# A change to a kernel

A Trainium2 kernel in raw Bass. Each change is traced through the code before it is run; then its result is given, and at the end why.

## The inputs

From the reference program:

~~~python
D_MODEL = 1024
BATCH = 1
SEQ = 256
DEPTH = 2
HEAD_DIM = 64
EPS = 1e-6
SWA_Q_HEADS = 8
SWA_KV_HEADS = 2
SWA_GROUP = SWA_Q_HEADS // SWA_KV_HEADS
WINDOW = 128
BLOCK = 128
SWA_WIDTH = SWA_Q_HEADS * HEAD_DIM
KV_WIDTH = SWA_KV_HEADS * HEAD_DIM
SSM_WIDTH = D_MODEL // 2
SSM_GROUP_CH = 16
SSM_GROUPS = SSM_WIDTH // SSM_GROUP_CH
SSM_STATE = 64
DT_MIN = 0.001
DT_MAX = 0.1
EVEN_IN = SWA_WIDTH + 2 * KV_WIDTH + SSM_WIDTH
EVEN_MIX = SWA_WIDTH + SSM_WIDTH
SB_HEADS = D_MODEL // HEAD_DIM
SB_WIDTH = SB_HEADS * HEAD_DIM
SB_BLOCK = 128
D_FF = -(-8 * D_MODEL // (3 * 256)) * 256
N_EVEN = (DEPTH + 1) // 2
N_ODD = DEPTH // 2
DEPTH_2 = 1
M_HEADS = 4
M_HEAD_DIM = 128
M_WIDTH = M_HEADS * M_HEAD_DIM
CONV_W = 4
CHUNK = 128
A_HEADS = 8
A_HEAD_DIM = 64
A_WIDTH = A_HEADS * A_HEAD_DIM
DIL_PATTERNS = ((128, 1), (512, 4), (2048, 16))
N_BUCKETS = 32
MAX_DISTANCE = 2048
MIX_WIDTH = M_WIDTH + A_WIDTH
IN_COLS = 3 * M_WIDTH + 2 * M_HEADS + 3 * A_WIDTH
PEER_HEADS = 8
def setup_inputs(seed=0):
    out = dict(first_inputs(seed))
    for name, value in second_inputs(seed + 1).items():
        if name != "x":
            out[name + "_2"] = value
    return out
def setup_inputs(seed=0):
    import zlib
    import numpy as np
    out = dict(_drawn_inputs(seed))
    spreads = {}
    factors = {'even_norm': 7.186,
     'q_norm': 8.0,
     'k_norm': 8.0,
     'sinks': 4.777,
     'ssm_a_re': 8.0,
     'ssm_b_re': 3.072,
     'ssm_b_im': 3.118,
     'ssm_c_re': 3.052,
     'ssm_c_im': 3.043,
     'ssm_b_glu': 8.0,
     'odd_norm': 4.078,
     'norm1_g_2': 4.67,
     'conv_b_2': 6.433,
     'ig_b_2': 200.0,
     'mh_norm_g_2': 8.0,
     'skip_m_2': 8.0,
     'qn_g_2': 8.0,
     'kn_g_2': 8.0,
     'norm2_g_2': 8.0,
     'w_query_2': 5.814,
     'sub_keys1_2': 5.986,
     'sub_keys2_2': 5.9,
     'expert_u_2': 6.449,
     'expert_v_2': 5.792}
    for name, (base, spread) in spreads.items():
        noise = np.random.default_rng([zlib.crc32(name.encode()), seed]).standard_normal(out[name].shape)
        drawn = base * np.exp(spread * noise) if base else spread * noise
        out[name] = __import__('jax').numpy.asarray(drawn.astype(out[name].dtype))
    for name, factor in factors.items():
        out[name] = (out[name] * factor).astype(out[name].dtype)
    return out
~~~

## The kernel

This version passes the check below. Parts that the changes do not touch are left out, as marked.

~~~python
from contextlib import ExitStack
import numpy as np
import concourse.bass as bass
from concourse import mybir
P = 128
D = 1024
T = 256
NT = T // P
KC = D // P
RING = 3
UNROLL = 2 * RING
FC = 2816 // P
HD = 64
SG = 16
NH = 8
MH = 4
# ... lines 17 to 19 left out
NE1 = 128
HALF = NE1 // 2
# ... lines 22 to 33 left out
C2 = TWO_PI - C1
ROUND = 12582912.0
PI_LO = 3.1415925
# ... lines 37 to 48 stand in the diff
def strip_names():
    names = []
    def mlp(n):
# ... lines 52 to 62 left out
        names += [("odd", "q", j), ("odd", "k", j)]
    names += [("odd", "out", j) for j in range(8)]
    mlp("mlp1")
# ... lines 66 to 72 stand in the diff
STRIPS = strip_names()
AT = {name: n for n, name in enumerate(STRIPS)}
NS = len(STRIPS)
CONST = {}
PARAM = {}
def _columns(table, widths):
    at = 0
# ... lines 80 to 83 left out
N_CONST = _columns(CONST, [
    ("ident", P), ("ones", P), ("head_sel", P), ("all_sel", MH * MH), ("neg_tri", P), ("neg_ones", P), ("iota", P),
    ("window_mask", 3 * P), ("strict_mask", 3 * P), ("causal_mask", 3 * P), ("dilated_mask", 3 * P),
    ("dilated_count", 3 * P), ("head_row", MH * P), ("eps", 1), ("tokens", 0)])
N_PARAM = _columns(PARAM, [
    ("even_norm", KC), ("mlp0_norm", KC), ("odd_norm", KC), ("mlp1_norm", KC), ("mix_norm", KC),
    ("peer_norm", KC), ("q_norm", 1), ("k_norm", 1), ("sinks", NH), ("a_re", SG), ("a_im", SG),
    ("log_dt", SG), ("ssm_d", 4), ("b_glu", 4), ("conv_w", 16), ("conv_b", 4), ("ig_b", 1),
    ("fg_b", 1), ("mh_norm", MH), ("skip", MH), ("qn", 4), ("kn", 4)])
def build(nc, A, out):
    with ExitStack() as ctx:
# ... lines 95 to 104 left out
        hT_hi = sb("hT_hi", [P, KC, T], F32R)
        hT_lo = sb("hT_lo", [P, KC, T], F32R)
# ... lines 107 to 117 left out
        ps = ctx.enter_context(nc.psum_tensor("ps", [P, 8, 512], F32))
        def k(name, a=0, b=None):
            lo, hi = CONST[name]
            return const[:, lo + a:(hi if b is None else lo + b)]
        def prm(name, a=0, b=None):
            lo, hi = PARAM[name]
            return param[:, lo + a:(hi if b is None else lo + b)]
# ... lines 125 to 141 left out
        e_qk = L(5, T)
        e_v = L(NT, P)
# ... lines 144 to 157 left out
        L.at = e_mark
        e_h = L(4, 2, T)
        e_S = L(NH, 3 * P)
        e_PT = L(NH, 3 * P)
        e_sm = L(6, 2 * NH)
        e_y = L(4, T)
        e_mixT = L(KC, T)
# ... lines 165 to 183 left out
        m_sz = L(4, T)
        m_vm = L(NT, 512)
        m_va = L(NT, 512)
        m_qk = L(8, T)
        m_pT_at = L.at
        m_sq = L(8, T)
        m_rt = L(8, T)
        m_PT = Lay(m_pT_at)(NH, 3 * P)
        m_S = L(NH, 3 * P)
        m_bias = L(NH, T)
# ... lines 194 to 200 left out
        m_hm = Lay(m_d_at)(MH, T)
        m_s = L(MH, 3 * P)
        m_em = L(MH, T)
        m_dn = L(MH, T)
        m_sm = L(6, 2 * NH)
        m_mixT = L(KC, T)
# ... lines 207 to 239 left out
        mix_high = sem("mix_high")
        mix_low = sem("mix_low")
        a_ready = sem("a_ready")
        a_high = sem("a_high")
        evac = sem("evac")
# ... lines 245 to 253 left out
        rt_used = sem("rt_used")
        rt_ready = sem("rt_ready")
        score_done = sem("score_done")
        score_out = sem("score_out")
# ... lines 258 to 261 left out
        pT_out = sem("pT_out")
        pv_done = sem("pv_done")
        pv_out = sem("pv_out")
# ... lines 265 to 291 left out
        qkm_out = sem("qkm_out")
# ... lines 293 to 299 left out
        den_abs = sem("den_abs")
# ... lines 301 to 303 left out
        hm_used = sem("hm_used")
# ... lines 305 to 323 left out
        class Chain:
            def __init__(self, eng, s):
                self.eng, self.s, self.n = eng, s, 0
            def add(self, ins):
                self.n += 1
                ins.then_inc(self.s, 1)
            def wait(self):
                self.eng.wait_ge(self.s, self.n)
            def link(self, ins):
                self.add(ins)
                self.wait()
# ... lines 335 to 345 left out
        def small_wait(eng, name):
            eng.wait_ge(small_in[SMALL.index(name)], 16 * SMALL_N[name])
# ... lines 348 to 363 left out
        def _(pe):
            def split(n, i=None):
                pe.wait_ge(low_ready, n + 1 if i is None else UNROLL * i + (n + 1))
                return w_hi[:, n % RING, :], w_lo[:, n % RING, :]
# ... lines 368 to 381 left out
            nproj = [0]
            def proj_bank():
                m = nproj[0]
                nproj[0] += 1
                if m >= 2:
                    pe.wait_ge(evac, m - 1)
                return 4 + m % 2
            def proj_fm(name, fresh=None):
                w = split(AT[name])
                strip_fm(ps[:, proj_bank(), 0:T], w, fresh)
# ... lines 392 to 400 left out
            def proj_tm_pair(name, g, fresh=None):
                b = proj_bank()
                for half in range(2):
                    w = split(AT[name + (2 * g + half,)])
                    for a in range(NT):
                        for c in range(4):
                            input_ready(fresh, 4 * half + c)
                            cols, tok = slice(c * T, (c + 1) * T), slice(a * P, (a + 1) * P)
                            mm = mm3(ps[:, b, a * T:(a + 1) * T], hT_hi[:, 4 * half + c, tok],
                                     hT_lo[:, 4 * half + c, tok], w[0][:, cols], w[1][:, cols],
# ... lines 411 to 413 left out
            def norm(i):
                for a in range(NT):
                    pe.wait_ge(diag_ready, NT * i + a + 1)
                    for c in range(KC):
# ... lines 418 to 422 left out
            def rows(w, hi, lo, first, last):
                for a in range(NT):
                    for b in range(2):
                        tok, cols = slice(a * P, (a + 1) * P), slice(b * 512, (b + 1) * 512)
                        mm = mm3(ps[:, 2 * a + b, :], hi[:, tok], lo[:, tok], w[0][:, cols],
                                 w[1][:, cols], first, last, skip_group_check=True)
# ... lines 429 to 439 stand in the diff
                                   start=(c == 0), stop=(c == chunks - 1))
                mm.then_inc(sq_summed, 1)
            def head_spread(rows, table, chunks, bank):
                table = table.rearrange("p a b -> p (a b)")
                for n, c in enumerate(chunks):
# ... lines 445 to 462 stand in the diff
                        pe.wait_ge(pT_out, NH * t + n - 3)
                    for b in range(3):
# ... lines 465 to 477 stand in the diff
                    mm = pe.matmul(o[:, P:T], v[:, 1, vc:vc + HD], pT[:, n, T:3 * P], start=False,
                                   stop=True, skip_group_check=True)
                    if n % 2:
                        mm.then_inc(pv_done, 1)
            def even():
                for j in range(4):
                    proj_fm(("even", "u", j), None if j else 0)
                proj_fm(("even", "k", 0))
                for j in range(4):
                    proj_fm(("even", "q", j))
# ... lines 488 to 490 left out
                small_wait(pe, "ssm")
                pe.wait_ge(rs_ready, 1)
                head_spread(e_rt, e_rt[:, 1:5, :], range(5), 1)
                def bu(c):
                    if c >= 2:
                        pe.wait_ge(bu_used, c - 1)
                    lo = 32 * (c % 4)
                    for part in range(2):
                        mm = pe.matmul(ps[:, 6 + c % 2, part * T:(part + 1) * T],
                                       e_B[lo:lo + 32, part, c // 4, :], e_uT[lo:lo + 32, c // 4, :],
                                       start=True, stop=True)
                    mm.then_inc(bu_done, 1)
                def y(c):
# ... lines 504 to 506 left out
                    lo = 32 * (c % 4)
                    for part in range(2):
                        mm = pe.matmul(ps[lo:lo + 32, 4 + (c // 4) % 2, 0:T], e_CW[:, part, c, :],
                                       e_h[:, c % 4, part, :], start=(part == 0),
                                       stop=(part == 1), skip_group_check=True)
                    mm.then_inc(y_done, 1)
# ... lines 513 to 519 stand in the diff
                    if c == 0:
                        pe.wait_ge(evac, nproj[0])
                    y(c)
# ... lines 523 to 529 stand in the diff
                        out_rows(0, "even", [c - 10])
                pe.wait_ge(y_low, 4)
                for s in range(2):
                    w = split(AT[("even", "glu", s)])
                    for j in range(2):
                        for c in range(4):
                            cols = slice(c * T + j * P, c * T + (j + 1) * P)
                            mm = mm3(ps[:, 4 + s, j * T:(j + 1) * T], w[0][:, cols], w[1][:, cols],
                                     hT_hi[:, 4 + c, :], hT_lo[:, 4 + c, :], c == 0, c == 3)
                    mm.then_inc(strip_done, 1)
                out_rows(0, "even", range(4, 8))
            def mlp(n, name):
                base = AT[(name, "gate", 0)]
                def gate_up(strip, bank, i=None, fresh=None):
                    for part in range(2):
                        strip_fm(ps[:, bank + 2 * part, 0:T], split(strip + part, i),
                                 None if part else fresh)
                def down(strip, c, i=None):
                    w = split(strip, i)
# ... lines 549 to 563 left out
            def odd():
                for g in range(4):
                    proj_tm_pair(("odd", "v"), g, None if g else 2)
                def z(j):
                    pe.wait_ge(evac, nproj[0])
                    if j >= 2:
                        pe.wait_ge(w_masked, j - 1)
                    for h in (2 * j, 2 * j + 1):
                        lo = HD * (h % 2)
# ... lines 573 to 611 left out
            def mix():
# ... lines 613 to 623 left out
                small_wait(pe, "mix")
# ... lines 625 to 630 left out
                for n in ("qa", "ka"):
                    for j in range(4):
                        proj_fm(("mix", n, j))
                for g in range(2):
                    proj_tm_pair(("mix", "va"), g)
                    if g == 0:
                        pe.wait_ge(sq_ready, 2)
                        head_sums(m_sq, 8, 6)
# ... lines 639 to 654 stand in the diff
                        pe.wait_ge(rt_used, 3)
                    if h >= 2:
                        pe.wait_ge(s_ready, h - 1)
                    pe.matmul(ps[:, b, 0:T], m_km[:, h, 0:P], m_qm[:, h, :], start=True, stop=True)
                    pe.matmul(ps[:, b, T:3 * P], m_km[:, h, P:T], m_qm[:, h, P:T], start=True,
                              stop=True).then_inc(st_done, 1)
# ... lines 661 to 691 stand in the diff
                def key_scores(s):
                    pe.wait_ge(evac, first + s + 1)
                    if s >= 2:
# ... lines 695 to 701 left out
                for s in range(2 * PH):
                    proj_fm(("peer", "q", s), None if s else 5)
# ... lines 704 to 706 left out
                pe.wait_ge(evac, nproj[0])
                base = AT[("peer", "u", 0)]
                def up(e, i=None):
                    w = split(base + e, i)
# ... lines 711 to 769 left out
            small_wait(pe, "const")
# ... lines 771 to 776 left out
        def _(sc):
# ... lines 778 to 784 left out
            nproj = [0]
            split = [0]
            def high(n, i=None):
# ... lines 788 to 793 left out
                sc.activation(w_hi[:, n % RING, :], ring[:, n % RING, :], ACT.Copy).then_inc(high_ready, 1)
            def high_to(n):
                for m in range(split[0], min(n + 1, n_strips)):
                    high(m)
                split[0] = max(split[0], n + 1)
            def mix_split(i, mixT, js):
                for j in js:
                    sc.activation(hT_hi[:, j, :], mixT[:, j, :], ACT.Copy).then_inc(mix_high, 1)
            def norm(i):
                if i == 0:
                    small_wait(sc, "x")
                    small_wait(sc, "const")
                    small_wait(sc, "param")
# ... lines 807 to 821 left out
                for c in range(KC // 2):
                    sc.wait_ge(turned, 4 * i + c + 1)
                    for cc in range(2):
                        ins = sc.activation(hT_hi[:, 2 * c + cc, :], ps[:, norm_bank(i, c), cc * T:(cc + 1) * T],
                                            ACT.Copy, scale=prm(NORMS[i], 2 * c + cc, 2 * c + cc + 1))
                    ins.then_inc(hT_high, 1)
                high_to(first + RING - 1)
            def out_of(name, dst, src=None, func=ACT.Copy, width=T, **kw):
                high_to(AT[name] + RING - 1)
                sc.wait_ge(strip_done, AT[name] + 1)
                b = 4 + nproj[0] % 2
                nproj[0] += 1
                sc.activation(dst, ps[:, b, 0:width] if src is None else src(b), func, **kw).then_inc(evac, 1)
            def out_of_pair(name, g, dst):
                out_of(name + (2 * g + 1,), dst[:, :, g * T:(g + 1) * T],
                       lambda b: ps[:, b, :].rearrange("p (a c) -> p a c", a=NT))
            def softmax(t, S, sm, sink):
                sc.wait_ge(shifted, t + 1)
                f = S.rearrange("p a b -> p (a b)")
# ... lines 841 to 853 stand in the diff
                sc.activation(e_p[:, 3, :], e_p[:, 1, :], ACT.Exp).then_inc(prm_act, 1)
                sc.wait_ge(prm_dve, 2)
                sc.activation(e_p[:, 9, :], e_p[:, 6, :], ACT.Sin).then_inc(prm_act, 1)
                sc.activation(e_p[:, 10, :], e_p[:, 7, :], ACT.Sin).then_inc(prm_act, 1)
                for j in range(4):
                    out_of(("even", "u", j), e_uT[:, j, :])
                out_of(("even", "k", 0), e_qk[:, 4, :])
                for j in range(4):
                    out_of(("even", "q", j), e_qk[:, j, :])
                out_of(("even", "v", 0), e_v.rearrange("p a b -> p (a b)"))
                sc.wait_ge(sq_summed, 1)
# ... lines 865 to 871 stand in the diff
                for j in range(4):
                    sc.wait_ge(y_sum, j + 1)
                    sc.activation(e_y[:, j, :], e_y[:, j, :], ACT.Gelu_apprx_tanh).then_inc(y_gelu, 1)
                    if j == 0:
                        high_to(AT[("even", "glu", 1)])
                sc.wait_ge(y_gelu, 4)
                for j in range(4):
                    sc.activation(hT_hi[:, 4 + j, :], e_y[:, j, :], ACT.Copy).then_inc(y_high, 1)
                for s in range(2):
                    sc.wait_ge(strip_done, AT[("even", "glu", s)] + 1)
                    for j in range(2):
                        sc.activation(e_sq[:, 2 * s + j, :], ps[:, 4 + s, j * T:(j + 1) * T], ACT.Sigmoid,
                                      bias=prm("b_glu", 2 * s + j, 2 * s + j + 1)).then_inc(glu_sig, 1)
                sc.wait_ge(glu_out, 1)
                mix_split(0, e_mixT, range(4, 8))
                high_to(AT[("even", "out", 7)])
            def mlp(n, name):
                base = AT[(name, "gate", 0)]
# ... lines 890 to 906 left out
            def odd():
                for g in range(4):
                    out_of_pair(("odd", "v"), g, o_v)
                def softplus(j):
# ... lines 911 to 915 left out
                    sc.activation(o_t, o_t, ACT.Ln, bias=1.0).then_inc(z_log, 1)
# ... lines 917 to 922 left out
                def ov_copy(j):
                    sc.wait_ge(ov_done, j + 1)
                    sc.activation(o_mixT[:, j, :], ps[:, 6 + j % 2, 0:T], ACT.Copy).then_inc(ov_out, 1)
# ... lines 926 to 942 left out
            def mix():
                r = m_row[0:MH]
                high_to(AT[("mix", "if", 0)] + RING - 1)
                sc.wait_ge(strip_done, AT[("mix", "if", 0)] + 1)
# ... lines 947 to 949 left out
                sc.activation(r[:, 1, :], ps[FG_AT:FG_AT + MH, b, 0:T], ACT.Identity,
                              bias=prm("fg_b")[FG_AT:FG_AT + MH]).then_inc(evac, 1)
                sc.wait_ge(evac, nproj[0])
                ch.link(sc.activation(r[:, 2, :], r[:, 1, :], ACT.Abs))
                ch.link(sc.activation(r[:, 2, :], r[:, 2, :], ACT.Exp, scale=-1.0))
                sc.activation(r[:, 2, :], r[:, 2, :], ACT.Ln, bias=1.0).then_inc(gate_act, 1)
# ... lines 956 to 960 left out
                sc.activation(m_rc.rearrange("p a b -> p (a b)"), ps[:, 7, 0:3 * MH],
                              ACT.Copy).then_inc(cols_out, 1)
# ... lines 963 to 965 left out
                for h in range(MH):
                    sc.wait_ge(qkm_done, h + 1)
                    ch.add(sc.activation(m_qm[:, h, :], ps[:, h, 0:T], ACT.Copy))
                    sc.activation(m_km[:, h, :], ps[:, h, T:2 * T], ACT.Copy,
                                  scale=P ** -0.5).then_inc(qkm_out, 1)
                for n, at in (("qa", 0), ("ka", 4)):
                    for j in range(4):
                        out_of(("mix", n, j), m_qk[:, at + j, :])
                out_of_pair(("mix", "va"), 0, m_va)
                sc.wait_ge(sq_summed, 2)
# ... lines 976 to 981 stand in the diff
                    for n, col in ((0, 0), (1, 2), (2, 1)):
                        ins = sc.activation(m_d[:, h, n * P:(n + 1) * P], m_x[:, h, n * P:(n + 1) * P],
                                            ACT.Exp, bias=m_rc[:, col, h:h + 1])
                        if n < 2:
# ... lines 986 to 1005 stand in the diff
                    sc.activation(r_sc[:, s].rearrange("p a b -> p (a b)"), ps[:, 6 + s % 2, 0:T],
                                  ACT.Copy).then_inc(key_out, 1)
                for s in range(2 * PH):
                    if s >= 2:
                        sc.wait_ge(key_done, s - 1)
                    out_of(("peer", "q", s), r_q[:, s % 2, :])
# ... lines 1012 to 1014 left out
                base = AT[("peer", "u", 0)]
# ... lines 1016 to 1022 left out
                high_to(base + RING - 2)
# ... lines 1024 to 1040 left out
                def act_high(e, i=None):
                    src = act[:, e, :] if i is None else act[:, bass.ds(UNROLL * i + e, 1), :].rearrange(
                        "p a t -> p (a t)")
                    sc.activation(a_hi[:, e % 2, :], src, ACT.Copy).then_inc(a_high, 1)
# ... lines 1045 to 1048 left out
                sc.wait_ge(gate_free, NE1 + 2)
                act_high(HALF)
                half_tiles(sc, HALF, value_high, -2)
                sc.wait_ge(strip_done, base + NE1 - 2)
                act_high(NE1 - 1)
                sc.wait_ge(strip_done, AT[LASTS[5]] + 1)
                sc.activation(xn[:, 1, :], ps[:, 2:4, :].rearrange("p a b -> p (a b)"),
                              ACT.Copy).then_inc(yT_out, 1)
            for n, body in enumerate([even, lambda: mlp(0, "mlp0"), odd, lambda: mlp(1, "mlp1"), mix,
                                      peer][:STAGES]):
# ... lines 1059 to 1061 left out
        def _(ve):
            ch = Chain(ve, dve_chain)
            def tt(o, a, b, op):
                return ve.tensor_tensor(o, a, b, op)
            def low(n, i=None):
# ... lines 1067 to 1075 stand in the diff
                if i:
                    for a in range(NT):
                        if a == 0:
                            ve.wait_ge(first_half, i)
                        else:
                            ve.wait_ge(strip_done, AT[LASTS[i - 1]] + 1)
# ... lines 1082 to 1084 left out
                else:
                    small_wait(ve, "x")
                    small_wait(ve, "const")
                    small_wait(ve, "param")
# ... lines 1089 to 1093 left out
                for c in range(KC // 2):
                    ve.wait_ge(hT_high, 4 * i + c + 1)
                    for cc in range(2):
                        j = 2 * c + cc
                        ins = ve.scalar_tensor_tensor(out=hT_lo[:, j, :], in0=ps[:, norm_bank(i, c), cc * T:(cc + 1) * T],
                                                      scalar=prm(NORMS[i], j, j + 1),
                                                      in1=hT_hi[:, j, :].bitcast(F32), op0=ALU.mult,
                                                      op1=ALU.subtract)
                    ins.then_inc(hT_low, 1)
            def bc(a, axis, shape):
                return a.unsqueeze(axis).broadcast_to(shape)
            def invert(n, rows):
                ve.wait_ge(rt_ready, n)
                ve.reciprocal(rows, rows).then_inc(rs_ready, 1)
            def head_norm(t, qk, gains, bank):
                ve.wait_ge(rt_wide, t)
                for n, (c, g) in enumerate(gains):
                    ins = ve.scalar_tensor_tensor(out=qk[:, c, :], in0=qk[:, c, :], scalar=g,
# ... lines 1112 to 1124 stand in the diff
                parts = ((S[:, :, 0:P], 0, P), (S[:, :, P:3 * P], NH, 2 * P))
                for s, at, w in parts:
                    ch.add(ve.tensor_reduce(sm[:, 0, at:at + NH], s, AX, ALU.max))
                ch.wait()
                if sink is not None:
                    m = sm[:, 0, :].rearrange("p (a h) -> p a h", a=2)
                    ch.link(tt(m, m, bc(sink, 1, [P, 2, NH]), ALU.max))
                    ch.add(tt(sm[:, 2, :].rearrange("p (a h) -> p a h", a=2),
                              bc(sink, 1, [P, 2, NH]), m, ALU.subtract))
                s, at, w = parts[0]
                ch.add(tt(s, s, bc(sm[:, 0, at:at + NH], 2, [P, NH, w]), ALU.subtract))
                s, at, w = parts[1]
                tt(s, s, bc(sm[:, 0, at:at + NH], 2, [P, NH, w]), ALU.subtract).then_inc(shifted, 1)
            def softmax_out(t, S, sm, count, sink):
                ve.wait_ge(exp_done, t + 1)
                if count is not None:
                    ch.link(tt(S, S, bc(count, 1, [P, NH, 3 * P]), ALU.mult))
                parts = ((S[:, :, 0:P], 0, P), (S[:, :, P:3 * P], NH, 2 * P))
                for s, at, w in parts:
                    ch.add(ve.tensor_reduce(sm[:, 1, at:at + NH], s, AX, ALU.add))
                ch.wait()
                if sink:
                    ch.link(tt(sm[:, 1, :], sm[:, 1, :], sm[:, 2, :], ALU.add))
                ch.link(ve.reciprocal(sm[:, 3, :], sm[:, 1, :]))
                for s, at, w in parts:
                    ins = tt(s, s, bc(sm[:, 3, at:at + NH], 2, [P, NH, w]), ALU.mult)
                    if at == 0:
                        ch.add(ins)
                ins.then_inc(probs, 1)
            def even():
                small_wait(ve, "ssm")
# ... lines 1156 to 1158 left out
                tt(p(1), prm("a_re"), p(0), ALU.mult).then_inc(prm_dve, 1)
# ... lines 1160 to 1200 left out
                while n < T:
                    if n == P:
                        ve.wait_ge(evac, 9)
                        tt(e_sq, e_qk, e_qk, ALU.mult).then_inc(sq_ready, 1)
# ... lines 1205 to 1224 left out
                def ssm(c):
# ... lines 1226 to 1231 left out
                    ch.add(tt(zt0, src, bc(e_cos[:, c, :], 1, [P, 2, T]), ALU.mult))
                    tt(zt1, src, bc(e_sin[:, c, :], 1, [P, 2, T]), ALU.mult).then_inc(bu_used, 1)
# ... lines 1234 to 1240 left out
                def y(j):
                    ve.wait_ge(y_done, 4 * j + 4)
                    ve.scalar_tensor_tensor(out=e_y[:, j, :], in0=e_uT[:, j, :], scalar=prm("ssm_d", j, j + 1),
                                            in1=ps[:, 4 + j % 2, 0:T], op0=ALU.mult,
                                            op1=ALU.add).then_inc(y_sum, 1)
# ... lines 1246 to 1253 stand in the diff
                for c in range(6, SG):
                    ssm(c)
                    if c % 4 == 0 and c >= 8:
                        y(c // 4 - 2)
                    if c == 9:
                        mix_split(0, e_mixT, range(4))
                        ve.wait_ge(low_ready, AT[("even", "out", 0)])
                    if 9 <= c < 15:
                        low(AT[("even", "out", 0)] + c - 9)
                y(2)
                y(3)
                for j in range(4):
                    ve.wait_ge(y_high, j + 1)
                    tt(hT_lo[:, 4 + j, :], e_y[:, j, :], hT_hi[:, 4 + j, :].bitcast(F32),
                       ALU.subtract).then_inc(y_low, 1)
                ve.wait_ge(glu_sig, 4)
                tt(e_mixT[:, 4:8, :], e_y, e_sq[:, 0:4, :], ALU.mult).then_inc(glu_out, 1)
                mix_split(0, e_mixT, range(4, KC))
# ... lines 1272 to 1320 left out
            def mix():
# ... lines 1322 to 1330 left out
                ch.wait()
# ... lines 1332 to 1340 left out
                for j in range(4):
                    ve.wait_ge(evac, GATE_EVAC + 1 + j + 1)
                    cw = lambda i: prm("conv_w", 4 * j + i, 4 * j + i + 1)
                    o = m_cv[:, j, :]
                    ch.link(ve.tensor_scalar(o, m_up[:, j, 0:T], cw(0), prm("conv_b", j, j + 1),
                                             ALU.mult, ALU.add))
                    for i in range(1, 4):
                        ins = ve.scalar_tensor_tensor(out=o, in0=m_up[:, j, i:T + i], scalar=cw(i), in1=o,
                                                      op0=ALU.mult, op1=ALU.add)
# ... lines 1350 to 1367 stand in the diff
                ve.wait_ge(den_abs, MH)
# ... lines 1369 to 1392 stand in the diff
                tt(m_s[:, h, :], ps[:, 6 + h % 2, 0:3 * P], m_d[:, h, :], ALU.mult).then_inc(s_ready, 1)
            def peer():
# ... lines 1395 to 1401 left out
                for s in range(2 * PH):
# ... lines 1403 to 1405 left out
                    if s % 2:
                        h = s // 2
                        for a in range(NT):
                            ch.link(tt(r_c[:, a, :].rearrange("p (a b) -> p a b", a=TOPK),
                                       bc(r_v[:, a, s - 1, :], 2, [P, TOPK, TOPK]),
# ... lines 1411 to 1451 left out
                def one_hot(half, g, i=None):
                    tok = slice(4 * g, 4 * g + 4) if i is None else bass.ds(4 * UNROLL * i + 4 * g, 4)
                    wide, narrow = [P, 4, P], [P, 4, HALF]
                    tt(oh_first[:, g % 2], bc(iota_b[:, HALF * half:HALF * (half + 1)], 1, narrow),
                       bc(key_at[:, 0, tok], 2, narrow), ALU.is_equal).then_inc(first_ready, 1)
# ... lines 1457 to 1490 left out
                ve.wait_ge(gelu_done, NE1)
                half_tiles(ve, 0, gate_second, -1)
                apply_gates(1, HALF - 1)
                ve.wait_ge(gate_free, NE1 + 2)
                act_low(HALF)
                half_tiles(ve, HALF, lambda e, i: act_low(e + 1, i), -1)
                ve.wait_ge(strip_done, AT[LASTS[5]] + 1)
# ... lines 1498 to 1512 left out
        def _(po):
# ... lines 1514 to 1518 left out
            def lows(first, last):
                for n in range(AT[first], AT[last] + 1):
                    low(n)
# ... lines 1522 to 1535 left out
            po.wait_ge(low_ready, AT[("even", "out", 4)])
            lows(("even", "out", 4), ("even", "out", 7))
            if STAGES >= 2:
                lows(("mlp0", "gate", 0), ("mlp0", "up", 0))
            if STAGES >= 3:
                po.wait_ge(low_ready, AT[("odd", "v", 0)])
                lows(("odd", "v", 0), ("odd", "v", 7))
                for j in range(9):
                    if j < 8:
                        lows(("odd", "q", j), ("odd", "k", j))
# ... lines 1546 to 1551 left out
                        ins.then_inc(sp_masked, 1)
                lows(("odd", "out", 0), ("odd", "out", 7))
            if STAGES >= 4:
# ... lines 1555 to 1561 stand in the diff
                    low(base + n)
                base = AT[("peer", "u", 0)]
                with po.Fori(0, 2 * NE1 // UNROLL) as i:
                    for e in range(UNROLL):
                        low(base + e, i)
                for e in range(2 * NE1 // UNROLL * UNROLL, 2 * NE1):
                    low(base + e)
def _constants():
# ... lines 1570 to 1576 left out
    put("all_sel", np.tile(np.eye(MH).reshape(1, -1), (P, 1)))
# ... lines 1578 to 1598 left out
def _layout(v):
    f = {n: np.asarray(a) for n, a in v.items()}
    strips = np.empty((NS, P, D), np.float32)
    def cols(w, at, rows=D):
# ... lines 1603 to 1616 left out
    for j in range(8):
        rows = np.concatenate([HD * j + ar(HD), HD * (j + 4) + ar(HD)]) if j < 4 else P * j + ar(P)
# ... lines 1619 to 1629 left out
    def put_pairs(name, w, first, n):
        for j in range(n):
            rows = D // 2 * (j % 2)
# ... lines 1633 to 1637 left out
    at = {"u": 0, "z": 1024, "qa": 1544, "ka": 2056}
# ... lines 1639 to 1653 left out
    def prm(name, w):
        param[:w.shape[0], PARAM[name][0]:PARAM[name][1]] = w
# ... lines 1656 to 1666 left out
    prm("q_norm", np.tile(f["q_norm"][0], 2)[:, None])
    prm("k_norm", np.tile(f["k_norm"][0], 2)[:, None])
    order = [n // 2 + 4 * (n % 2) for n in range(NH)]
# ... lines 1670 to 1699 left out
~~~

## The check

Each version is built for the chip and then run in the instruction-level simulator with its race detector on. The run must end, and the outputs must be finite and agree with the reference within bounds. A version can fail by a data race, a semaphore race, a deadlock, NaN or inf, wrong values, a read of memory that it has not written, or a refusal by the build. The simulator fills memory that was never written with NaN and refuses most reads of bytes that still belong to an earlier tile.

## Change 1, to the kernel above

~~~diff
--- before.py
+++ after.py
@@ -37,12 +37,13 @@
 STAGES = 6
 NORMS = ["even_norm", "mlp0_norm", "odd_norm", "mlp1_norm", "mix_norm", "peer_norm"]
 LASTS = [("even", "out", 7), ("mlp0", "down", FC - 1), ("odd", "out", 7), ("mlp1", "down", FC - 1),
-         ("mix", "out", 7), ("peer", "v", NE1 - 1)]
+         ("mix", "out", 3), ("peer", "v", NE1 - 1)]
 STAGE_OF = {"mlp0": 1, "mlp1": 3}
 EVEN_HEADS = [(n // 2, n % 2, 4, HD * (n % 2)) for n in range(NH)]
 MIX_HEADS = [(n // 2, n % 2, 4 + n // 2, HD * n) for n in range(NH)]
 EXP_AT = 6
 FG_AT = 32
+MIX_ORDER = (4, 5, 6, 7, 0, 1, 2, 3)
 GATE_EVAC = 10 + 20
 SMALL = ["x", "const", "param", "ssm", "keys", "mix"]
 SMALL_N = {"x": 1, "const": 1, "param": 1, "ssm": 3, "keys": 1, "mix": 3}
@@ -66,7 +67,7 @@
     names += [("mix", "if", 0)] + [("mix", "u", j) for j in range(4)]
     names += [("mix", "vm", j) for j in range(4)]
     names += [("mix", n, j) for n in ("qa", "ka", "va", "z") for j in range(4)]
-    names += [("mix", "out", j) for j in range(8)]
+    names += [("mix", "out", j) for j in MIX_ORDER]
     names += [("peer", "q", j) for j in range(2 * PH)]
     names += [("peer", "u", e) for e in range(NE1)] + [("peer", "v", e) for e in range(NE1)]
     return names
@@ -429,11 +430,12 @@
                     if last and a == 0:
                         mm.then_inc(first_half, 1)
                 mm.then_inc(strip_done, 1)
-            def out_rows(i, name, js=range(KC)):
-                for j in js:
-                    pe.wait_ge(mix_low, KC * i + j + 1)
-                    rows(split(AT[(name, "out", j)]), hT_hi[:, j, :], hT_lo[:, j, :], j == 0,
-                         j == KC - 1)
+            def out_rows(i, name, ns, order=range(KC)):
+                for n in ns:
+                    j = order[n]
+                    pe.wait_ge(mix_low, KC * i + n + 1)
+                    rows(split(AT[(name, "out", j)]), hT_hi[:, j, :], hT_lo[:, j, :], n == 0,
+                         n == KC - 1)
             def head_sums(sq, chunks, bank):
                 for c in range(chunks):
                     mm = pe.matmul(ps[0:16, bank, 0:T], k("head_sel", 16 * c, 16 * c + 16), sq[:, c, :],
@@ -445,18 +447,18 @@
                     mm = pe.matmul(ps[:, bank + n // 2, (n % 2) * T:(n % 2 + 1) * T],
                                    table[0:16, c * P:(c + 1) * P], rows[0:16, 0, :], start=True, stop=True)
                 mm.then_inc(rt_wide, 1)
-            def attention(t, qk, heads, bank, ns=range(NH)):
+            def attention(t, qk, heads):
                 pe.wait_ge(rt_used, 3 if t else 1)
-                for n in ns:
+                for n in range(NH):
                     jq, half, jk, vc = heads[n]
                     if n >= 4:
                         pe.wait_ge(score_out, NH * t + n - 3)
                     lo, hi = HD * half, HD * half + HD
-                    pe.matmul(ps[:, bank + n % 4, 0:P], qk[lo:hi, jq, 0:P], qk[lo:hi, jk, 0:P],
+                    pe.matmul(ps[:, n % 4, 0:P], qk[lo:hi, jq, 0:P], qk[lo:hi, jk, 0:P],
                               start=True, stop=True)
-                    pe.matmul(ps[:, bank + n % 4, P:3 * P], qk[lo:hi, jq, P:T], qk[lo:hi, jk, :],
+                    pe.matmul(ps[:, n % 4, P:3 * P], qk[lo:hi, jq, P:T], qk[lo:hi, jk, :],
                               start=True, stop=True).then_inc(score_done, 1)
-            def attention_out(t, heads, v, probs_s, pT, bank):
+            def attention_out(t, heads, v, probs_s, pT):
                 pe.wait_ge(probs, t + 1)
                 for n in range(NH):
                     if n >= 4:
@@ -465,13 +467,12 @@
                         mm = pe.transpose(ps[:, n % 4, b * P:(b + 1) * P],
                                           probs_s[:, n, b * P:(b + 1) * P], ident)
                     mm.then_inc(pT_done, 1)
-                if bank < 4:
-                    pe.wait_ge(pT_out, NH * (t + 1))
+                pe.wait_ge(pT_out, NH * (t + 1))
                 for n, (jq, half, jk, vc) in enumerate(heads):
                     pe.wait_ge(pT_out, NH * t + n + 1)
                     if n % 2 == 0 and n >= 4:
                         pe.wait_ge(pv_out, 4 * t + n // 2 - 1)
-                    b = bank + (n // 2) % 2
+                    b = (n // 2) % 2
                     o = ps[HD * half:HD * half + HD, b, 0:T]
                     pe.matmul(o, v[:, 0, vc:vc + HD], pT[:, n, 0:T], start=True, stop=False,
                               skip_group_check=True)
@@ -513,7 +514,7 @@
                 small_wait(pe, "ssm")
                 bu(0)
                 bu(1)
-                attention(0, e_qk, EVEN_HEADS, 0)
+                attention(0, e_qk, EVEN_HEADS)
                 for c in range(SG):
                     if c >= 4 and c % 4 == 0 and c >= 8:
                         pe.wait_ge(y_sum, c // 4 - 1)
@@ -523,7 +524,7 @@
                     if c + 2 < SG:
                         bu(c + 2)
                     if c == 6:
-                        attention_out(0, EVEN_HEADS, e_v, e_S, e_PT, 0)
+                        attention_out(0, EVEN_HEADS, e_v, e_S, e_PT)
                     if 10 <= c < 14:
                         if c == 10:
                             pe.wait_ge(pv_out, 4)
@@ -639,16 +640,19 @@
                 pe.wait_ge(rs_ready, 2)
                 pe.wait_ge(cols_out, 1)
                 head_spread(m_rt, m_rt[:, 4:8, :], range(4), 6)
+                for j in range(4):
+                    proj_fm(("mix", "z", j))
+                    if j == 0:
+                        pe.wait_ge(rt_used, 2)
+                        head_spread(m_rt, m_rt[:, 4:8, :], range(4, 8), 6)
+                    if j == 1:
+                        pe.wait_ge(qkm_out, MH)
+                        attention(1, m_qk, MIX_HEADS)
+                pe.wait_ge(score_out, 2 * NH)
                 for h in range(MH):
-                    pe.wait_ge(qkm_out, h + 1)
                     pe.matmul(ps[:, h, :], k("head_row", h * P, (h + 1) * P)[0:MH],
                               m_row[0:MH, 4:6, :].rearrange("p a b -> p (a b)"), start=True,
                               stop=True).then_inc(bcast_done, 1)
-                for j in range(4):
-                    proj_fm(("mix", "z", j))
-                    if j == 2:
-                        pe.wait_ge(rt_used, 2)
-                        head_spread(m_rt, m_rt[:, 4:8, :], range(4, 8), 6)
                 for h in range(MH):
                     b = 6 + h % 2
                     if h == 0:
@@ -661,31 +665,31 @@
                 for h in range(MH):
                     pe.wait_ge(s_ready, h + 1)
                     if h == 0:
+                        pe.wait_ge(evac, nproj[0])
                         pe.wait_ge(em_out, MH)
                     vh = m_vm[:, :, h * P:(h + 1) * P]
                     for at, l0, l1 in ((0, vh[:, 0, :], vh[:, 1, :]), (T, ones, ones)):
-                        pe.matmul(ps[:, h, at:at + T], l0, m_s[:, h, 0:T], start=(at == 0), stop=False,
+                        pe.matmul(ps[:, 4 + h, at:at + T], l0, m_s[:, h, 0:T], start=(at == 0), stop=False,
                                   skip_group_check=True)
-                        mm = pe.matmul(ps[:, h, at + P:at + T], l1, m_s[:, h, T:3 * P], start=False,
+                        mm = pe.matmul(ps[:, 4 + h, at + P:at + T], l1, m_s[:, h, T:3 * P], start=False,
                                        stop=True, skip_group_check=True)
                     mm.then_inc(num_done, 1)
-                pe.wait_ge(evac, nproj[0])
-                attention(1, m_qk, MIX_HEADS, 4, range(4))
+                attention_out(1, MIX_HEADS, m_va, m_S, m_PT)
+                pe.wait_ge(pv_out, 8)
+                out_rows(2, "mix", range(3), MIX_ORDER)
                 pe.wait_ge(hm_sq, 1)
                 for h in range(MH):
-                    mm = pe.matmul(ps[0:MH, 0, 0:T], k("all_sel", MH * h, MH * h + MH), m_dn[:, h, :],
+                    mm = pe.matmul(ps[0:MH, 4, 0:T], k("all_sel", MH * h, MH * h + MH), m_dn[:, h, :],
                                    start=(h == 0), stop=(h == MH - 1))
                 mm.then_inc(hm_summed, 1)
-                attention(1, m_qk, MIX_HEADS, 4, range(4, NH))
+                out_rows(2, "mix", [3], MIX_ORDER)
                 pe.wait_ge(rs_ready, 3)
                 for h in range(MH):
-                    mm = pe.matmul(ps[:, h // 2, (h % 2) * T:(h % 2 + 1) * T],
+                    mm = pe.matmul(ps[:, 4 + h // 2, (h % 2) * T:(h % 2 + 1) * T],
                                    k("head_row", h * P, (h + 1) * P)[0:MH], m_row[0:MH, 9, :], start=True,
                                    stop=True)
                 mm.then_inc(hm_wide, 1)
-                pe.wait_ge(hm_used, 1)
-                attention_out(1, MIX_HEADS, m_va, m_S, m_PT, 6)
-                out_rows(2, "mix")
+                out_rows(2, "mix", range(4, KC), MIX_ORDER)
             def peer():
                 first = nproj[0]
                 small_wait(pe, "keys")
@@ -841,13 +845,13 @@
                 if sink:
                     ch.add(sc.activation(sm[:, 2, :], sm[:, 2, :], ACT.Exp))
                 sc.activation(f, f, ACT.Exp).then_inc(exp_done, 1)
-            def attention_out(t, pT, mixT, at, bank):
+            def attention_out(t, pT, mixT, at):
                 for n in range(NH):
                     sc.wait_ge(pT_done, NH * t + n + 1)
                     sc.activation(pT[:, n, :], ps[:, n % 4, 0:3 * P], ACT.Copy).then_inc(pT_out, 1)
                 for j in range(4):
                     sc.wait_ge(pv_done, 4 * t + j + 1)
-                    sc.activation(mixT[:, at + j, :], ps[:, bank + j % 2, 0:T], ACT.Copy).then_inc(pv_out, 1)
+                    sc.activation(mixT[:, at + j, :], ps[:, j % 2, 0:T], ACT.Copy).then_inc(pv_out, 1)
             def even():
                 sc.activation(e_p[:, 0, :], prm("log_dt"), ACT.Exp).then_inc(prm_act, 1)
                 sc.wait_ge(prm_dve, 1)
@@ -865,7 +869,7 @@
                 sc.activation(e_rt[0:16, 0, :], ps[0:16, 0, 0:T], ACT.Sqrt, bias=k("eps")[0:16],
                               scale=1.0 / HD).then_inc(rt_ready, 1)
                 softmax(0, e_S, e_sm, True)
-                attention_out(0, e_PT, e_mixT, 0, 0)
+                attention_out(0, e_PT, e_mixT, 0)
                 sc.wait_ge(pv_out, 4)
                 mix_split(0, e_mixT, range(4))
                 high_to(AT[("even", "out", 2)])
@@ -976,6 +980,9 @@
                 sc.activation(m_rt[0:16, 0, :], ps[0:16, 6, 0:T], ACT.Sqrt, bias=k("eps")[0:16],
                               scale=1.0 / HD).then_inc(rt_ready, 1)
                 out_of_pair(("mix", "va"), 1, m_va)
+                for j in range(4):
+                    out_of(("mix", "z", j), m_sz[:, j, :], func=ACT.Sigmoid)
+                softmax(1, m_S, m_sm, False)
                 sc.wait_ge(cols_out, 1)
                 for h in range(MH):
                     sc.wait_ge(expo_in, h + 1)
@@ -986,20 +993,20 @@
                             ch.add(ins)
                     ins.then_inc(expo_out, 1)
                     sc.activation(m_em[:, h, :], ps[:, h, T:2 * T], ACT.Exp, scale=-1.0).then_inc(em_out, 1)
-                for j in range(4):
-                    out_of(("mix", "z", j), m_sz[:, j, :], func=ACT.Sigmoid)
                 for h in range(MH):
                     sc.wait_ge(num_done, h + 1)
-                    sc.activation(m_dn[:, h, :], ps[:, h, T:2 * T], ACT.Abs).then_inc(den_abs, 1)
+                    sc.activation(m_dn[:, h, :], ps[:, 4 + h, T:2 * T], ACT.Abs).then_inc(den_abs, 1)
+                attention_out(1, m_PT, m_mixT, 4)
+                sc.wait_ge(pv_out, 8)
+                mix_split(2, m_mixT, MIX_ORDER[:4])
+                high_to(AT[("mix", "out", MIX_ORDER[4])])
                 sc.wait_ge(hm_summed, 1)
-                sc.activation(r[:, 9, :], ps[0:MH, 0, 0:T], ACT.Sqrt, bias=k("eps")[0:MH],
+                sc.activation(r[:, 9, :], ps[0:MH, 4, 0:T], ACT.Sqrt, bias=k("eps")[0:MH],
                               scale=1.0 / P).then_inc(rt_ready, 1)
-                softmax(1, m_S, m_sm, False)
-                attention_out(1, m_PT, m_mixT, 4, 6)
+                high_to(AT[("mix", "out", MIX_ORDER[5])])
                 sc.wait_ge(ym_ready, 1)
-                sc.wait_ge(pv_out, 8)
-                mix_split(2, m_mixT, range(KC))
-                high_to(AT[("mix", "out", 7)])
+                mix_split(2, m_mixT, MIX_ORDER[4:])
+                high_to(AT[("mix", "out", MIX_ORDER[7])])
             def peer():
                 def key_copy(s):
                     sc.wait_ge(key_done, s + 1)
@@ -1067,9 +1074,10 @@
                 ve.wait_ge(high_ready, n + 1 if i is None else UNROLL * i + (n + 1))
                 tt(w_lo[:, n % RING, :], ring[:, n % RING, :], w_hi[:, n % RING, :].bitcast(F32),
                    ALU.subtract).then_inc(low_ready, 1)
-            def mix_split(i, mixT, js=range(KC)):
-                for j in js:
-                    ve.wait_ge(mix_high, KC * i + j + 1)
+            def mix_split(i, mixT, ns=range(KC), order=range(KC)):
+                for n in ns:
+                    j = order[n]
+                    ve.wait_ge(mix_high, KC * i + n + 1)
                     tt(hT_lo[:, j, :], mixT[:, j, :], hT_hi[:, j, :].bitcast(F32),
                        ALU.subtract).then_inc(mix_low, 1)
             def norm(i):
@@ -1112,13 +1120,13 @@
                                                   in1=ps[:, bank + n // 2, (n % 2) * T:(n % 2 + 1) * T],
                                                   op0=ALU.mult, op1=ALU.mult)
                 ins.then_inc(rt_used, 1)
-            def softmax_in(t, S, sm, masks, sink, bank):
+            def softmax_in(t, S, sm, masks, sink):
                 for n in range(NH):
                     ve.wait_ge(score_done, NH * t + n + 1)
                     lo, hi = masks(n)
-                    ch.add(ve.scalar_tensor_tensor(out=S[:, n, 0:P], in0=ps[:, bank + n % 4, 0:P],
+                    ch.add(ve.scalar_tensor_tensor(out=S[:, n, 0:P], in0=ps[:, n % 4, 0:P],
                                                    scalar=HD ** -0.5, in1=lo, op0=ALU.mult, op1=ALU.add))
-                    ve.scalar_tensor_tensor(out=S[:, n, P:3 * P], in0=ps[:, bank + n % 4, P:3 * P],
+                    ve.scalar_tensor_tensor(out=S[:, n, P:3 * P], in0=ps[:, n % 4, P:3 * P],
                                             scalar=HD ** -0.5, in1=hi, op0=ALU.mult,
                                             op1=ALU.add).then_inc(score_out, 1)
                 ve.wait_ge(score_out, NH * (t + 1))
@@ -1246,8 +1254,7 @@
                 ssm(0)
                 ssm(1)
                 mask = k("window_mask")
-                softmax_in(0, e_S, e_sm, lambda n: (mask[:, 0:P], mask[:, P:3 * P]), prm("sinks"),
-                           0)
+                softmax_in(0, e_S, e_sm, lambda n: (mask[:, 0:P], mask[:, P:3 * P]), prm("sinks"))
                 for c in range(2, 6):
                     ssm(c)
                 softmax_out(0, e_S, e_sm, None, True)
@@ -1350,18 +1357,21 @@
                         if i < 3:
                             ch.link(ins)
                     ins.then_inc(conv_done, 1)
+                small_wait(ve, "mix")
+                ch.add(tt(m_bias, m_bias, bc(k("dilated_mask", P, 3 * P), 1, [P, NH, T]), ALU.add))
                 ve.wait_ge(evac, GATE_EVAC + 15)
                 tt(m_sq, m_qk, m_qk, ALU.mult).then_inc(sq_ready, 1)
                 invert(2, m_rt[0:16, 0, :])
+                for n, name in enumerate(("qn", "kn")):
+                    head_norm(2 + n, m_qk, [(4 * n + j, prm(name, j, j + 1)) for j in range(4)], 6)
+                ch.wait()
+                softmax_in(1, m_S, m_sm, lambda n: (m_bias[:, n, P:T], m_bias[:, n, :]), None)
                 for h in range(MH):
                     ve.wait_ge(bcast_done, h + 1)
                     x = m_x[:, h, :]
                     ch.add(tt(x[:, 0:T], ps[:, h, 0:T], k("causal_mask", 0, T), ALU.add))
                     tt(x[:, T:3 * P], ps[:, h, P:T], k("causal_mask", T, 3 * P), ALU.add).then_inc(expo_in, 1)
-                small_wait(ve, "mix")
-                ch.add(tt(m_bias, m_bias, bc(k("dilated_mask", P, 3 * P), 1, [P, NH, T]), ALU.add))
-                for n, name in enumerate(("qn", "kn")):
-                    head_norm(2 + n, m_qk, [(4 * n + j, prm(name, j, j + 1)) for j in range(4)], 6)
+                softmax_out(1, m_S, m_sm, k("dilated_count"), False)
                 for h in range(MH):
                     decay(h)
                 f = lambda a: a.rearrange("p a b -> p (a b)")
@@ -1369,24 +1379,22 @@
                 ve.wait_ge(em_out, MH)
                 ch.link(tt(f(m_dn), f(m_dn), f(m_em), ALU.max))
                 ch.link(ve.reciprocal(f(m_dn), f(m_dn)))
-                ch.link(tt(m_hm, ps[:, 0:MH, 0:T], m_dn, ALU.mult))
+                mix_split(2, m_mixT, range(4), MIX_ORDER)
+                ch.link(tt(m_hm, ps[:, 4:4 + MH, 0:T], m_dn, ALU.mult))
                 tt(f(m_dn), f(m_hm), f(m_hm), ALU.mult).then_inc(hm_sq, 1)
                 for h in range(MH):
                     ch.add(ve.tensor_scalar(m_cs[:, h, :], m_cT[:, h, :], prm("skip", h, h + 1), None, ALU.mult))
-                softmax_in(1, m_S, m_sm, lambda n: (m_bias[:, n, P:T], m_bias[:, n, :]), None, 4)
                 invert(3, r[:, 9, :])
                 ve.wait_ge(hm_wide, 1)
-                tt(f(m_hm), f(m_hm), f(ps[:, 0:2, :]), ALU.mult).then_inc(hm_used, 1)
+                tt(f(m_hm), f(m_hm), f(ps[:, 4:6, :]), ALU.mult).then_inc(hm_used, 1)
                 ve.wait_ge(hm_used, 1)
                 for h in range(MH):
                     ch.add(ve.scalar_tensor_tensor(out=m_hm[:, h, :], in0=m_hm[:, h, :],
                                                    scalar=prm("mh_norm", h, h + 1), in1=m_cs[:, h, :],
                                                    op0=ALU.mult, op1=ALU.add))
                 ch.wait()
-                ve.wait_ge(evac, GATE_EVAC + 1 + 20)
                 tt(m_mixT[:, 0:4, :], m_hm, m_sz, ALU.mult).then_inc(ym_ready, 1)
-                softmax_out(1, m_S, m_sm, k("dilated_count"), False)
-                mix_split(2, m_mixT)
+                mix_split(2, m_mixT, range(4, KC), MIX_ORDER)
             def decay(h):
                 ve.wait_ge(st_done, h + 1)
                 ve.wait_ge(expo_out, h + 1)
@@ -1555,7 +1563,7 @@
                 lows(("mlp1", "gate", 0), ("mlp1", "up", 0))
             if STAGES >= 5:
                 po.wait_ge(low_ready, AT[("mix", "if", 0)])
-                lows(("mix", "if", 0), ("mix", "out", 7))
+                lows(("mix", "if", 0), LASTS[4])
             if STAGES >= 6:
                 base = AT[("peer", "q", 0)]
                 for n in range(2 * PH):
~~~

### Trace

1. The hunks in order.
   - Constants: `LASTS[4]` becomes ("mix","out",3), and `MIX_ORDER` is added.
   - Strip names: the mix out strips are listed in `MIX_ORDER`.
   - PE `out_rows`: takes positions `ns` and an `order`, with no default for `ns`.
   - PE `attention`/`attention_out`: lose `bank` and use banks 0-3 for scores, 0-1 for PV; the even calls follow.
   - PE `mix`: z projections first, the second `head_spread` after z0, scores after z1 in banks 0-3, then broadcasts in 0-3, numerators in 4-7, PV, out strips interleaved, `hm` sum in bank 4, spread in banks 4-5.
   - ACT: `attention_out` on banks 0-1; z and `softmax(1)` before the exponents; Abs on banks 4-7; two `mix_split` halves with `high_to`.
   - DVE: `mix_split` with order; `softmax_in` on banks 0-3; `m_bias`, `head_norm` and `softmax_in` moved before the `bcast_done` loop, `softmax_out` after it; the `evac` wait before the `m_sz` product removed.
   - Pool: `lows(("mix","if",0), LASTS[4])`.

2. Strip numbering. `AT` is built from `names`, so the out strips follow z3 as 4,5,6,7,0,1,2,3, call them p0..p7. `LASTS[4]` is p7, so Pool's range covers p0..p7, and norm 5 waits on p7's `strip_done`. In `rows`, `n == 0` starts and `n == KC-1` stops with `first_half`, so the right matmuls carry the flags. The layout lines that fill the mix out strips are left out, as is the odd call of `out_rows`. The even calls pass their list explicitly.

3. Banks 0-3 before scores. Do the q/k tiles of the matrix heads still live there? PE runs `pe.wait_ge(qkm_out, MH)` before `attention`, and ACT increments `qkm_out` after copying both halves of bank h. That closes it. `attention` then waits `rt_used` 3, which needs both `head_norm` calls: `rt_wide` 2 comes before z0, `rt_wide` 3 after z0, and the second spread into 6-7 waits `rt_used` 2. The first spread waits `rs_ready` 2 (bank 6 sums read) and `cols_out` (bank 7 read).

4. Could DVE stall before `softmax_in`? It waits `small_in` for "mix", already required of PE earlier in this stage; `evac` 45; `rt_ready` 2, which ACT gives before va pair 1; `rt_wide` 2 and 3. z0 needs evacuation only of va pair 0. None leads back to DVE. `m_bias` is read after `ch.wait()`, which counts its add.

5. Scores, n = 0, 4, 7: t = 1, so `score_done` 9..16. n = 4 rewrites bank 0 after `score_out` 9, the DVE read of n = 0. n = 7 waits 12. Then z2 and z3 wait only for z0 and z1 evacuations. ACT evacuates z before `softmax(1)`, which waits `shifted` 2; DVE reaches that without ACT's later work. There is no cycle.

6. Broadcast: `pe.wait_ge(score_out, 2 * NH)` frees banks 0-3. DVE reads bank h, raises `expo_in`; ACT reads the same bank only after that, so the two never collide on one bank, which the Trainium skill's PSUM page warns of. ACT's Exp over S precedes, so DVE's `exp_done` 2 in `softmax_out` arrives. ACT's loop needs only `expo_in`, which DVE finished before `softmax_out`.

7. Numerators in 4-7. Bank 4 and 5 held z: `pe.wait_ge(evac, nproj[0])`. Bank 6 held st for heads 0 and 2; numerator 2 goes there after `s_ready` 3, so `decay(2)` has read it. Bank 7 takes numerator 3 after `s_ready` 4. Head 0 of st waits `rt_used` 3, so the spread tables were read. Flags: start on columns 0:T clears the bank; the T part with start False finds clear bits and overwrites; the P:T and T+P parts add. That is the first-matmul rule of the skill's PSUM page.

8. PV. Transposes into 0-3 follow `em_out` 4, waited at h = 0 of the numerators, and em reads follow DVE's. n = 4 waits `pT_out` 9, and PV starts after `pT_out` 16. n = 4 of PV waits `pv_out` 5, n = 6 waits 6. ACT reads banks j%2 at `pv_done` 5..8, matching `(n // 2) % 2`. `m_PT` overlays `m_sq` and the first half of `m_rt`; their PE reads precede PE's transposes, and `rt_ready` and DVE's square precede too. `m_S` has its own span after `m_rt`. Whether any of the omitted declarations after `m_bias` overlays `m_S`, which is now written earlier, cannot be seen.

9. hT reuse. ACT writes hT_hi columns 4..7 after `pv_out` 8, having waited `strip_done` of z3, the last projection. DVE writes hT_lo after `mix_high` 17..20, hence later. PE position n waits `mix_low` 17+n; DVE counts in the same order. Position 4 is j = 0, waits 21.

10. Ring trace. After z3, `high_to(AT+2)` has reached p1. `high_to(p4)` does p2 (slot of z3), p3 (slot of p0), p4 (slot of p1). p0 and p1 need `mix_low` 17, 18; DVE reaches its `mix_split(range(4))` after `den_abs` 4 and `em_out`, both given by ACT before PV. PE runs p0..p2, then `hm_sq`. ACT, past p4, waits `hm_summed`. PE sums into bank 4 after `hm_sq`, which follows DVE's read of `ps[:, 4:8]`. p3 is already split. ACT's `high_to(p5)` needs p2 done, and it was issued earlier. `hm_wide` into banks 4-5 waits `rs_ready` 3, after ACT's Sqrt read bank 4. Then `ym_ready`, `mix_high` 21..24, and p6, p7 split after p3, p4. The chain ends.

11. Out rows write banks 0-3 after `pe.wait_ge(pv_out, 8)`; banks 2-3 were freed by `pT_out` 16. Until `first_half` DVE and ACT touch only 4-7, and then DVE reads banks 0-1, which PE has finished, so no collision.

12. The removed `evac` wait: who orders ACT's Sigmoid into `m_sz` before DVE's product? PE waits every `evac` before the numerators, these raise `num_done`, ACT's Abs raises `den_abs`, and DVE waits `den_abs` 4. The order is carried through.

13. `m_hm` overlays `m_d`: DVE reads `m_d` in `decay`, and chained instructions stand between. `m_dn` is squared in after its last read and PE reads after `hm_sq`. `inverse(3)` reads row 9 after `rt_ready` 3. The name in step 13 should be `invert(3)`; the values stand.

14. Peer: bank parity uses the same count on both sides; for norm 5, banks 4-5 are free since p4's `mix_low` follows `hm_used`.

15. Weighing. No fault is met in the printed lines. The riskiest new access is the numerator write to banks 6-7, closed by `pe.wait_ge(s_ready, h + 1)`, with the removed `evac` wait next, closed through `den_abs`. Left over are the unseen layout and odd lines. The forecast is a pass.

Verdict before the run: it passes the check (chance of passing: 87 in 100).

### Result

The version passed the check.

## Why change 1 passed

A near version deadlocked:

~~~text
DeadlockException: Deadlock detected!
simulate(): machine quiescent with 53 timeline(s) still parked — deadlock:
  core 0 I-3400: parked on SemWait { wait: SyncWait { sync_type: semaphore, id: 106, ant_name: Some("low_ready"), wait_mode: sem_ge_imm, wait_value: Some(214), wait_reg: None }, receive_overhead_ns: 29 }
  core 0 I-6502: parked on SemWait { wait: SyncWait { sync_type: semaphore, id: 100, ant_name: Some("strip_landed0"), wait_mode: sem_ge_imm, wait_value: Some(1168), wait_reg: None }, receive_overhead_ns: 4 }
[cut]
~~~

From that version to this one:

~~~diff
--- before.py
+++ after.py
@@ -1564,5 +1564,5 @@
             if STAGES >= 5:
                 po.wait_ge(low_ready, AT[("mix", "if", 0)])
-                lows(("mix", "if", 0), ("mix", "out", 7))
+                lows(("mix", "if", 0), LASTS[4])
             if STAGES >= 6:
                 base = AT[("peer", "q", 0)]
~~~

The riskiest point is the Pool range. `names += [("mix", "out", j) for j in MIX_ORDER]` stores the strips as 4,5,6,7,0,1,2,3, so the strip named 7 is fourth and the strip named 3 is last. `lows` runs over `range(AT[first], AT[last] + 1)`. With `LASTS[4]`, now `("mix", "out", 3)`, it reaches all eight strips, and each gets its `low_ready` increment.

The near version kept `("mix", "out", 7)`. It stopped after the fourth out strip, and Pool went on to the peer strips. Nobody made the low halves of the strips named 0 to 3. PE's `split` waits for `low_ready` n + 1, so it stalls at the fifth out strip.

The message shows a wait for `low_ready` 214, which is strip 213. If the even block has 20 strips (part of that list is not printed), the mix out strips are 209 to 216 and 213 is exactly the fifth. That I-3400 is this PE wait is likely; the message names no engine. The wait on `strip_landed0` 1168 is likely the knock-on: 1168 = 16 · 73, and the 73rd strip of slot 0 is 216, which needs the slot that 213 holds.

The rule comes from the code: `low_ready` is a running count, and the range must follow list order.

On a chip. No chip run of this version is shown, and a pass in the simulator leaves that open.

The trace in hindsight. Step 2 decided it: "`LASTS[4]` is p7, so Pool's range covers p0..p7", the very line in which the deadlocked version differs. One step is false. Step 5 says "z2 and z3 wait only for z0 and z1 evacuations"; `proj_fm` also calls `split`, which waits for `low_ready`, and ACT's `high_to(AT[name] + RING - 1)` feeds that wait, so no cycle follows. Step 2 left the layout lines and the odd call of `out_rows` open, and step 8 left a possible overlay of `m_S` open; the pass settles these for the simulated run.

To carry over. When a list of streamed strips is reordered, check every range that names its end by a strip's name, on each engine that counts those strips, against the new last entry.
